# Sharing the low-part weight subtraction of the later gate slabs between the Vector engine and GpSimd

A Trainium2 kernel in raw Bass, reviewed for correctness before it was run.

## The reference

~~~python
import jax, jax.numpy as jnp
from jax import lax
import numpy as np
D_MODEL = 2048
BATCH = 1
SEQ = 1024
DEPTH = 1
D_MIX = D_MODEL
D_HGRN = D_MIX // 2
D_GLA = D_MIX - D_HGRN
HGRN_DK = 128
HGRN_HEADS = D_HGRN // HGRN_DK
HGRN_DV = D_HGRN // HGRN_HEADS
GLA_HEADS = 4
GLA_DK_TOTAL = D_GLA // 2
GLA_DK = GLA_DK_TOTAL // GLA_HEADS
GLA_DV = D_GLA // GLA_HEADS
GLA_GATE_RANK = 16
GLA_GATE_TAU = 16.0
PLE_DIM = 256
CHUNK = 64
EPS = 1e-6
IN_SPLITS = [D_HGRN, D_HGRN, D_HGRN, D_HGRN,
             GLA_DK_TOTAL, GLA_DK_TOTAL, D_GLA, D_GLA,
             GLA_GATE_RANK]
D_IN = sum(IN_SPLITS)
kernel_name = "hgrn2_gla_parallel_heads_ple"
def rms_norm(x, w):
    xf = x.astype(jnp.float32)
    y = xf * lax.rsqrt(jnp.mean(xf * xf, axis=-1, keepdims=True) + EPS)
    return (y * w.astype(jnp.float32)).astype(x.dtype)
def chunk_gated_linear_attention(q, k, v, log_g, scale):
    B, T, H, dk = q.shape
    dv = v.shape[-1]
    n = T // CHUNK
    def to_chunks(a):
        a = a.astype(jnp.float32).reshape(B, n, CHUNK, H, a.shape[-1])
        return jnp.transpose(a, (1, 0, 3, 2, 4))
    qc, kc, vc, gc = to_chunks(q * scale), to_chunks(k), to_chunks(v), to_chunks(log_g)
    causal = jnp.tril(jnp.ones((CHUNK, CHUNK), dtype=bool))[:, :, None]
    def step(S, inp):
        q_c, k_c, v_c, g_c = inp
        b = jnp.cumsum(g_c, axis=2)
        diff = b[:, :, :, None, :] - b[:, :, None, :, :]
        decay = jnp.where(causal, jnp.exp(jnp.where(causal, diff, 0.0)), 0.0)
        attn = jnp.einsum('bhik,bhjk,bhijk->bhij', q_c, k_c, decay)
        o = (jnp.einsum('bhij,bhjv->bhiv', attn, v_c)
             + jnp.einsum('bhik,bhkv->bhiv', q_c * jnp.exp(b), S))
        b_last = b[:, :, -1:, :]
        S = (jnp.exp(b_last[:, :, 0, :])[..., None] * S
             + jnp.einsum('bhjk,bhjv->bhkv', k_c * jnp.exp(b_last - b), v_c))
        return S, o
    S0 = jnp.zeros((B, H, dk, dv), jnp.float32)
    _, o = lax.scan(step, S0, (qc, kc, vc, gc))
    return jnp.transpose(o, (1, 0, 3, 2, 4)).reshape(B, T, H, dv)
def head_readout(o, norm_w, gate, n_heads, dv, dtype):
    B, T = o.shape[:2]
    o = rms_norm(o, norm_w.reshape(n_heads, dv))
    g = jax.nn.silu(gate.astype(jnp.float32)).reshape(B, T, n_heads, dv)
    return (o * g).reshape(B, T, n_heads * dv).astype(dtype)
def setup_inputs(seed: int = 0) -> dict:
    key = jax.random.key(seed)
    ks = jax.random.split(key, 16)
    f32 = jnp.float32
    nrm = lambda k, shape, s: (jax.random.normal(k, shape, f32) * s)
    gain = lambda k, shape: 1.0 + 0.02 * jax.random.normal(k, shape, f32)
    return {
        "x": jax.random.normal(ks[0], (BATCH, SEQ, D_MODEL), f32),
        "p": jax.random.normal(ks[1], (DEPTH, BATCH, SEQ, PLE_DIM), f32),
        "norm_mix_w": gain(ks[2], (DEPTH, D_MODEL)),
        "w_in": nrm(ks[3], (DEPTH, D_MODEL, D_IN), D_MODEL ** -0.5),
        "hgrn_lb": nrm(ks[4], (DEPTH + 1, D_HGRN), 0.1),
        "gla_gate_w2": nrm(ks[5], (DEPTH, GLA_GATE_RANK, GLA_DK_TOTAL), GLA_GATE_RANK ** -0.5),
        "gla_gate_b": nrm(ks[6], (DEPTH, GLA_DK_TOTAL), 0.01),
        "hgrn_norm_w": gain(ks[7], (DEPTH, D_HGRN)),
        "gla_norm_w": gain(ks[8], (DEPTH, D_GLA)),
        "w_out": nrm(ks[9], (DEPTH, D_MIX, D_MODEL), D_MIX ** -0.5),
        "ple_proj": nrm(ks[10], (DEPTH, PLE_DIM, D_MODEL), PLE_DIM ** -0.5),
        "ple_norm_w": gain(ks[11], (DEPTH, D_MODEL)),
        "ple_gate_norm_w": gain(ks[12], (DEPTH, D_MODEL)),
        "ple_gate_w": nrm(ks[13], (DEPTH, D_MODEL, D_MODEL), D_MODEL ** -0.5),
        "ple_gate_b": nrm(ks[14], (DEPTH, D_MODEL), 0.01),
        "final_norm_w": gain(ks[15], (D_MODEL,)),
    }
def reference(x, p, norm_mix_w, w_in, hgrn_lb, gla_gate_w2, gla_gate_b, hgrn_norm_w,
              gla_norm_w, w_out, ple_proj, ple_norm_w, ple_gate_norm_w, ple_gate_w,
              ple_gate_b, final_norm_w):
    B, T, _ = x.shape
    dtype = x.dtype
    lb_all = jnp.cumsum(jax.nn.softmax(hgrn_lb.astype(jnp.float32), axis=0), axis=0)
    offsets = np.cumsum(IN_SPLITS)[:-1].tolist()
    h = x
    for i in range(DEPTH):
        u = rms_norm(h, norm_mix_w[i])
        proj = u @ w_in[i]
        hq, hf, hi, hz, gq, gk, gv, gz, glr = jnp.split(proj, offsets, axis=-1)
        lb = lb_all[i]
        f = lb + (1.0 - lb) * jax.nn.sigmoid(hf.astype(jnp.float32))
        hshape = (B, T, HGRN_HEADS, HGRN_DK)
        o_h = chunk_gated_linear_attention(
            jax.nn.silu(hq.astype(jnp.float32)).reshape(hshape),
            (1.0 - f).reshape(hshape),
            hi.reshape(B, T, HGRN_HEADS, HGRN_DV),
            jnp.log(f).reshape(hshape),
            HGRN_DK ** -0.5)
        y_h = head_readout(o_h, hgrn_norm_w[i], hz, HGRN_HEADS, HGRN_DV, dtype)
        gate_logit = glr.astype(jnp.float32) @ gla_gate_w2[i].astype(jnp.float32) + gla_gate_b[i]
        log_a = jax.nn.log_sigmoid(gate_logit) / GLA_GATE_TAU
        gshape = (B, T, GLA_HEADS, GLA_DK)
        o_g = chunk_gated_linear_attention(
            gq.reshape(gshape), gk.reshape(gshape),
            gv.reshape(B, T, GLA_HEADS, GLA_DV), log_a.reshape(gshape),
            GLA_DK ** -0.5)
        y_g = head_readout(o_g, gla_norm_w[i], gz, GLA_HEADS, GLA_DV, dtype)
        y = jnp.concatenate([y_h, y_g], axis=-1) @ w_out[i]
        h = h + y.astype(dtype)
        e = rms_norm(p[i] @ ple_proj[i], ple_norm_w[i])
        gate = jax.nn.sigmoid(rms_norm(h, ple_gate_norm_w[i]) @ ple_gate_w[i] + ple_gate_b[i])
        h = h + (gate * e).astype(dtype)
    return rms_norm(h, final_norm_w)
_drawn_inputs = setup_inputs
def setup_inputs(seed=0):
    import zlib
    import numpy as np
    out = dict(_drawn_inputs(seed))
    spreads = {}
    factors = {'norm_mix_w': 3.28,
     'hgrn_lb': 8.0,
     'gla_gate_b': 30.002,
     'hgrn_norm_w': 86.989,
     'gla_norm_w': 91.462,
     'ple_norm_w': 200.0,
     'ple_gate_norm_w': 64.0,
     'ple_gate_b': 200.0,
     'final_norm_w': 20.712}
    for name, (base, spread) in spreads.items():
        noise = np.random.default_rng([zlib.crc32(name.encode()), seed]).standard_normal(out[name].shape)
        drawn = base * np.exp(spread * noise) if base else spread * noise
        out[name] = __import__('jax').numpy.asarray(drawn.astype(out[name].dtype))
    for name, factor in factors.items():
        out[name] = (out[name] * factor).astype(out[name].dtype)
    return out
~~~

## The kernel before

This version passed the check below.

Parts that the change does not touch are left out, as marked.

~~~python
from contextlib import ExitStack
import numpy as np
import concourse.bass as bass
from concourse import mybir
F32 = mybir.dt.float32
F32R = mybir.dt.float32r
U8 = mybir.dt.uint8
ALU = mybir.AluOpType
ACT = mybir.ActivationFunctionType
AX = mybir.AxisListType
P = 128
SEQ, D = 1024, 2048
KT = D // P
HALVES = 2
TH = SEQ // HALVES
C = 128
NC_ = TH // C
LEVELS = 7
NH, NG = 8, 4
HEADS = NH + NG
PLE = 256
RANK = 16
EPS = 1e-6
SCALE = float(P) ** -0.5
TAU = 16.0
LN_MIN = 1e-19
D_H = D // 2
TOKEN_TILES = 6
SLABS_H, SLABS_G = 4, 6
I_SLABS = NH * SLABS_H + NG * SLABS_G
E_SLABS, E_TILES = 2, HALVES * KT
OUT_SLABS = 28
GATE_SLABS = OUT_SLABS
SLABS = E_SLABS + HALVES * I_SLABS + OUT_SLABS + GATE_SLABS
E_SPLIT = KT - 4
def s_in(h):
    return E_SLABS + h * I_SLABS
S_OUT = E_SLABS + HALVES * I_SLABS
S_GATE = S_OUT + OUT_SLABS
HK = KT // 2
# ... lines 41 to 43 left out
OUT_TILES = [(h, c0 + c, 4 * what + c // 2, c % 2)
             for what, h, c0 in ((P2, 0, 0), (P7, 1, HK), (P4, 0, HK), (P3, 1, 0)) for c in range(HK)]
ENDS_AT = {(n, j): q for q, (h, c, n, j) in enumerate(OUT_TILES)}
FILL_NO = {0: 0, 1: 16, 2: 32, 10: 48, 11: 56, 12: 64, 13: 72, 14: 80, 4: 88, 21: 104, 22: 112, 23: 120, 20: 128, 24: 136}
GROUPS = (10, 11, 12, 13, 14)
GATE_GROUPS = (21, 22, 23, 20, 24)
T_BUFS = 4
GATE_PARTS = [(what, i) for what in (P1, P2, P6, P7, P4, P5, P3) for i in range(4)]
# ... lines 52 to 55 left out
G_TILES = [gate_tile(n, j) + (n, j) for n in range(GATE_SLABS) for j in range(2) if gate_tile(n, j)]
G_NO = {(n, j): q for q, (h, c, n, j) in enumerate(G_TILES)}
TOKEN_FIRST = HK
# ... lines 59 to 111 left out
def build(nc, x_feat, p, slabs, w_glr, w2, vec, lb_rows, masks, restart, ident_d, out, e_scratch, y_scratch, w_sums, t_sums, h_kept, h_signed, e_ready):
    with ExitStack() as ctx:
        def sb(name, shape, dt=F32):
            return ctx.enter_context(nc.sbuf_tensor(name, shape, dt))
        def sem(name):
            return ctx.enter_context(nc.semaphore(name))
# ... lines 118 to 210 left out
        def bank(name):
            return ctx.enter_context(nc.psum_tensor(name, [P, 512], F32))
# ... lines 213 to 216 left out
        N_TOK = TOKEN_TILES
        f_var, f_tok, f_tmp = small[:, 40:44], small[:, 44:48], small[:, 48:52]
        PART = TH // 2
# ... lines 220 to 223 left out
        Z_ORDER = list(range(TOKEN_FIRST + N_TOK, KT)) + list(range(TOKEN_FIRST))
# ... lines 225 to 229 left out
        ROWS_X, ROWS_E, ROWS_H, ROWS_F = (1, 2), (3, 4), (5, 6), (7, 8)
# ... lines 231 to 238 left out
        raw_loaded = [sem("raw_loaded0"), sem("raw_loaded1")]
        w_hi_ready, w_lo_ready = sem("w_hi_ready"), sem("w_lo_ready")
        act_hi_ready, act_lo_ready = sem("act_hi_ready"), sem("act_lo_ready")
        glr_ready, glrt_ready, glrw_hi = sem("glr_ready"), sem("glrt_ready"), sem("glrw_hi")
# ... lines 243 to 274 left out
        e_loaded = [sem(f"e_loaded{i}") for i in range(3)]
        early_loaded, early_stored = e_again[0:2], e_again[2:4]
        hs_ready = sem("hs_ready")
        h_out = [sem(f"h_out{i}") for i in range(6)]
        gt_copied, gt_summed = sem("gt_copied"), [sem("gt_summed0"), sem("gt_summed1")]
        t2_made, t2_stored, h_back = sem("t2_made"), sem("t2_stored"), t_in_loaded[4:8]
        gt_loaded = y_loaded[0:3]
        logit_at, early_made = sem("logit_at"), sem("early_made")
        fw_ready = sem("fw_ready")
        rows_ready, rvar_ready, ry0_ready = sem("rows_ready"), sem("rvar_ready"), sem("ry0_ready")
        xb_loaded = [sem("xb_loaded0"), sem("xb_loaded1")]
        h_sq, h_added = sem("h_sq"), sem("h_added")
        g2_sq, g2_sum, g2_ready = sem("g2_sq"), sem("g2_sum"), sem("g2_ready")
        f_scaled, out_stored = sem("f_scaled"), sem("out_stored")
        tok_ready, tok_factor, tok_scaled = sem("tok_ready"), sem("tok_factor"), sem("tok_scaled")
        diag_ready, fbc_ready = sem("diag_ready"), sem("fbc_ready")
        cols_hi, cols_lo = sem("cols_hi"), sem("cols_lo")
        z_arg, z_sig = sem("z_arg"), sem("z_sig")
        z_sum, z_sq, z_var, z_y0 = sem("z_sum"), sem("z_sq"), sem("z_var"), sem("z_y0")
        act_steps, vec_steps = sem("act_steps"), sem("vec_steps")
        def sp_no(h, i):
            return h * 3 * HEADS + i
        SIG_GATE = HALVES * (3 * NH + 2 * NG)
        def sig_no(h, i):
            return h * (3 * NH + 2 * NG) + i
        FILLS_AT = {n: [] for n in range(OUT_SLABS)}
        for k in range(HK):
            FILLS_AT[(5, 5, 5, 5, 6, 6, 7, 7)[k]].append((10, k))
            for a in (11, 12, 13, 14):
                FILLS_AT[4 * (a - 9) + k // 2].append((a, k))
            FILLS_AT[24 + k // 2].append((4, k))
        GATE_FILLS_AT = {n: [] for n in range(GATE_SLABS)}
        for k in range(HK):
            GATE_FILLS_AT[4 + k // 2].append((21, k))
            for u, a in enumerate((22, 23, 20, 24)):
                GATE_FILLS_AT[8 + 4 * u + k // 2].append((a, k))
        EARLY_AT = {n: range(HK + 3 * (n - 9), HK + 3 * (n - 9) + 3) for n in range(9, 16)}
        MADE_EARLY = range(HK, HK + 3 * len(EARLY_AT))
        BY_DMA = MADE_EARLY[:-1]
        SCALES_AT = {23: range(0, 2), 24: range(2, 5), 25: range(5, 9), 26: range(9, 13), 27: range(13, KT)}
        def tile_loaded(q):
            return e_loaded[q % 3], sum(16 if u in BY_DMA else 32 for u in range(q % 3, q + 1, 3))
        def h_added_back(q):
            return h_back[q % 4], 16 + (q - HK) // 4 * 16 + 16
        E_AT = {n: range(4 * (n - 8), 4 * (n - 8) + 4) for n in range(8, 16)}
        OUT_PAIR = t_of(S_OUT) // 2
        WIDE = 8
        out_banks = [acc[0], acc[1], tr_ps, ms_ps]
        out_free = [acc_free[0], acc_free[1], sem("tr_free"), sem("ms_free")]
        def out_place(n, j):
            return j if n < WIDE else n % 2 * 2 + j
        def out_turn(n):
            if n < WIDE:
                return OUT_PAIR + n
            return (n - WIDE) // 2 + (0 if n % 2 else OUT_PAIR + WIDE)
        def out_done(n):
            return tile_free(out_turn(n))
        def gate_place(n, j):
            return n % 2 * 2 + j
        def gate_turn(n):
            base = 10 if gate_place(n, 0) else OUT_PAIR + WIDE + 10
            return base + n // 2
        def gate_freed(n):
            return tile_free(gate_turn(n))
        def part_copied(what, c):
            n = GATE_PARTS.index((what, c // 2))
            return out_free[gate_place(n, c % 2)], gate_freed(n)
        def gate_use(a, k):
            return (22, 23, 24).index(a) * HK + k
        def gate_user(u):
            return fill_no((22, 23, 24)[u // HK], u % HK)
        def fill_no(a, k):
            return FILL_NO[a] + k + 1
        def t_place(a, k):
            return (0, 1, 4, 5, 6, 7, 0, 1)[k] if a == 10 else k % T_BUFS
        def fill_src(a, k):
            if a in GROUPS:
                return t_in[t_place(a, k)]
            if a in (20, 21):
# ... lines 354 to 371 left out
        Y_STORES = NH + NG
        block = ctx.enter_context(nc.Block())
        @block.sync
        def _(sp):
            W_OUT = E_SLABS + I_SLABS
            def load_slab(g, half=0):
                at = []
                if not isinstance(g, int):
                    at = [slabs[bass.ds(g - half * I_SLABS, 1), j, :, :].rearrange("o p n -> (o p) n") for j in range(2)]
                elif g >= S_OUT:
                    what, i = out_slab(g - S_OUT) if g < S_GATE else GATE_PARTS[g - S_GATE]
                    w0, u0 = (W_OUT, 0) if g < S_GATE else (W_OUT + KT, 4)
                    for c in (2 * i, 2 * i + 1):
                        at.append({P1: slabs[w0 + c, 0], P2: slabs[w0 + c, 1], P4: slabs[w0 + HK + c, 1],
# ... lines 386 to 389 left out
                for j in range(2):
                    sp.wait_ge(w_lo_ready, g * 2 + (j + 1))
                    sp.dma_start(w_raw[j][:, :], at[j]).then_inc(raw_loaded[j], 16)
            def load_w2(h, m):
                sp.wait_ge(hv_ready, m + (h * HEADS + NH + 1))
                sp.dma_start(w2_raw[:, :], w2[bass.ds(m + 1, 1), :, :].rearrange("o p n -> (o p) n") if not isinstance(m, int)
                             else w2[(m + 1) % NG]).then_inc(w2_loaded, 16)
            def load_x(h, q):
# ... lines 398 to 407 left out
            for j in range(2):
                sp.wait_ge(w_lo_ready, j + 1)
                sp.dma_start(w_raw[j][:, :], slabs[0, j, :, :]).then_inc(raw_loaded[j], 16)
                sp.dma_start(p_raw[j], p[j]).then_inc(p_loaded[j], 16)
            for q in range(4):
# ... lines 413 to 431 left out
            for h in range(HALVES):
# ... lines 433 to 445 left out
                for s in range(NH * SLABS_H + 2, NH * SLABS_H + 7):
                    load_slab(base + s)
                    if h and s < NH * SLABS_H + 6:
                        if s == NH * SLABS_H + 2:
                            sp.wait_ge(y_stored, HEADS * 16 + 16)
# ... lines 451 to 547 left out
            for n in range(GATE_SLABS):
# ... lines 549 to 564 left out
                if n == 9:
                    load_early(n)
                if n + 1 in EARLY_AT and n >= 9:
                    load_early(n + 1)
                for u in SCALES_AT.get(n - 1, ()):
# ... lines 570 to 573 left out
                if n == 4:
                    sp.wait_ge(copied, 2 * HK * 64)
                    sp.wait_ge(summed, 2 * HK * 64)
                if n + 3 < GATE_SLABS:
                    load_slab(S_GATE + n + 3)
            for u in SCALES_AT[GATE_SLABS - 1]:
                store_out(0, u)
            T0, T1 = TOKEN_FIRST, TOKEN_FIRST + N_TOK
# ... lines 582 to 594 left out
        def _(pool):
            for s, credit in ((w_lo_ready, 2), (acc_ready, 2), (acc_free[0], 1), (acc_free[1], 1), (out_free[2], 1), (out_free[3], 1),
                              (ls_ready, 1), (o_copied, 1), (y_ready, 1), (masked, 2), (y_stored, 16),
                              (e_added, 1)):
# ... lines 599 to 609 left out
            W_OUT = E_SLABS + I_SLABS
# ... lines 611 to 650 left out
            def load_t(a, k):
                src = {10: T1, 11: T2, 12: T3, 13: T4, 14: y_scratch[1, HK:KT]}[a]
                u = t_place(a, k)
                if a > 10:
                    pool.wait_ge(act_lo_ready, FILL_NO[a] + k + 1 - T_BUFS + (2 if a == 11 and k < 2 else 0))
                elif k == 0:
                    pool.wait_ge(kt_arg, HALVES * HEADS)
# ... lines 658 to 668 left out
                pool.wait_ge(y_stored, (HEADS + NH + c // 2) * 16 + 32)
                b21n, b22 = flat(y_scratch[0], HK + c, 2), flat(y_scratch[1], HK + c, 2)
                add_to(flat(T2, c, 2), b22).then_inc(t_summed, 16)
                add_to(flat(T3, c, 2), b22).then_inc(t_summed, 16)
                n_summed += 32
                if c == HK - 2:
                    for k in range(6, HK):
                        load_t(10, k)
                pool.wait_ge(t_summed, n_summed)
                g.dma_start(flat(T4, c, 2), flat(T2, c, 2)).then_inc(t_copied, 16)
                n_copied += 16
                pool.wait_ge(t_copied, n_copied)
                add_to(flat(T4, c, 2), b21n).then_inc(t_summed, 16)
                n_summed += 16
            pool.wait_ge(t_summed, n_summed)
            for a in GROUPS[1:]:
                for k in range(HK):
                    load_t(a, k)
            G3, G4 = t_sums[6], t_sums[7]
            added3, added4 = gt_summed
            no = {OUT_TILES[q][0:2]: q for q in range(2 * KT)}
            def hs_there(h, c):
                for q in (no[h, c], no[h, c + 1]):
                    pool.wait_ge(*tile_stored(q))
            pairs = range(0, HK, 2)
            for c in pairs:
                hs_there(1, c)
                hs_there(1, HK + c)
                pool.wait_ge(acc_ready, gate_done(3 + c // 4))
                g.dma_start(flat(G3, c, 2), flat(h_signed[1], c, 2)).then_inc(gt_copied, 16)
            pool.wait_ge(gt_copied, HK // 2 * 16)
            for c in pairs:
                pool.wait_ge(acc_ready, gate_done(5 + c // 4))
                add_to(flat(G3, c, 2), flat(h_signed[1], HK + c, 2)).then_inc(added3, 16)
            pool.wait_ge(t2_stored, HK * 16)
            for c in pairs:
                hs_there(0, HK + c)
                pool.wait_ge(acc_ready, gate_done(7 + c // 2))
                add_to(flat(G4, c, 2), flat(h_signed[0], HK + c, 2)).then_inc(added4, 16)
            for q in BY_DMA:
                h, c = G_TILES[q][0:2]
                pool.wait_ge(*tile_kept(no[h, c]))
                pool.wait_ge(g2_sum, q + 1)
                add_to(gate_at(h, c), h_kept[h, c]).then_inc(h_back[q % 4], 16)
        @block.tensor
        def _(pe):
            def passes(ps, lhs_hi, lhs_lo, rhs_hi, rhs_lo, start, stop):
                nc.tensor.matmul(ps, lhs_lo, rhs_hi, start=start, stop=False)
                nc.tensor.matmul(ps, lhs_hi, rhs_lo, start=False, stop=False)
                return nc.tensor.matmul(ps, lhs_hi, rhs_hi, start=False, stop=stop)
            def slab(g, par, pair, hooks=None, fill=None, frees=False, turned=False):
                hooks = hooks or {}
                pe.wait_ge(acc_free[par], pair + 1)
                for step in range(KT):
                    k = (step + HK) % KT if turned else step
                    if step % 8 == 0:
                        pe.wait_ge(w_hi_ready, g * 2 + (2 if turned else k // 8 + 1))
                        pe.wait_ge(w_lo_ready, g * 2 + (4 if turned else k // 8 + 3))
                    if fill is not None:
                        pe.wait_ge(act_hi_ready, fill_no(fill, k))
                        pe.wait_ge(act_lo_ready, fill_no(fill, k))
                    cols = slice((k % 8) * P, (k % 8 + 1) * P)
                    last = passes(acc[par][:, :], w_hi[par][:, k // 8, cols], w_lo[par][:, k // 8, cols],
                                  act_hi[:, k, :], act_lo[:, k, :], step == 0, step == KT - 1)
                    if step == KT - 1:
                        last.then_inc(acc_ready, 1)
                    elif frees and step % 2 == 1:
                        last.then_inc(act_free, 1)
                    if step in hooks:
                        hooks[step]()
            def out_parts(n, hooks):
                g, par, what = S_OUT + n, n % 2, out_slab(n)[0]
                place = 0 if what in (P2, P6, P4) else HK
                fill = {0: (2, 0), 4: (2, HK), 8: (10, 0), 12: (11, 0), 16: (12, 0), 20: (13, 0), 24: (14, 0)}.get(n)
                for j in range(2):
                    bank = out_banks[out_place(n, j)]
                    pe.wait_ge(out_free[out_place(n, j)], out_turn(n) + 1)
                    if n == WIDE + 1:
                        pe.wait_ge(y_ready, HALVES * HEADS + 1)
                    pe.wait_ge(w_hi_ready, g * 2 + (j + 1))
                    pe.wait_ge(w_lo_ready, g * 2 + (j + 3))
                    for k in range(HK):
                        if fill is not None and j == 0:
                            pe.wait_ge(act_hi_ready, fill_no(fill[0], fill[1] + k))
                            pe.wait_ge(act_lo_ready, fill_no(fill[0], fill[1] + k))
                        cols = slice(k * P, (k + 1) * P)
                        last = passes(bank[:, :], w_hi[par][:, j, cols], w_lo[par][:, j, cols],
                                      act_hi[:, place + k, :], act_lo[:, place + k, :],
                                      k == 0, k == HK - 1)
                        if k == HK - 1:
                            last.then_inc(acc_ready, 1)
                        elif n == OUT_SLABS - 1 and j == 1 and k % 2 == 1:
                            last.then_inc(act_free, 1)
                        if j * HK + k in hooks:
# ... lines 763 to 801 left out
            def readout(R, nb, h):
# ... lines 803 to 805 left out
                for c in range(NC_):
                    nc.tensor.matmul(so_view(nb, c), attn[:, c * C:(c + 1) * C],
                                     v_pos[:, c * nb * P:(c + 1) * nb * P], start=True, stop=h == 0 and c == 0)
                    if h or c:
                        last = nc.tensor.matmul(so_view(nb, c), qb[:, c * C:(c + 1) * C],
                                                s_in_t[:, c * nb * P:(c + 1) * nb * P], start=False, stop=True)
                last.then_inc(o_ready, 1)
            def o_transpose(R, nb, logit_no=None, glr_half=None):
                pe.wait_ge(on_ready, R + 1)
                if logit_no is not None:
                    pe.wait_ge(ls_ready, logit_no)
                if glr_half is not None:
                    pe.wait_ge(glrt_ready, glr_half + 1)
                for vb in range(nb):
# ... lines 820 to 849 left out
            def hgrn_iteration(h, n, rec_nb, first=False):
                r0 = h * HEADS + n
                R = r0 - 1
# ... lines 853 to 865 left out
            def gla_iteration(h, m, rec_nb, frees=False):
                r0 = h * HEADS + (m + NH)
                R = r0 - 1
# ... lines 869 to 881 left out
            for t in range(E_TILES):
# ... lines 883 to 885 left out
                for k in range(2):
# ... lines 887 to 889 left out
                    elif t % KT == 0 or (t == 4 and k == 1):
                        pe.wait_ge(w_hi_ready, es * 2 + (k + 1))
                        pe.wait_ge(w_lo_ready, es * 2 + (k + 3))
                    if t < 2:
                        pe.wait_ge(p_hi, 2 * h + (k + 1))
# ... lines 895 to 910 left out
            R = HALVES * HEADS - 1
# ... lines 912 to 918 left out
            def gate_parts(n, hooks):
# ... lines 920 to 922 left out
                for part in (range(2) if n == GATE_SLABS - 1 else (None,)):
                    for j in range(2):
# ... lines 925 to 927 left out
                        else:
                            pe.wait_ge(out_free[at], gate_turn(n) + 1)
                        pe.wait_ge(w_hi_ready, g * 2 + (j + 1))
                        pe.wait_ge(w_lo_ready, g * 2 + (j + 3))
                        to, toks = (out_banks[at][:, :], slice(0, TH)) if part is None else (z_ps[part][j], tokens(part))
                        for k in range(HK):
# ... lines 934 to 980 left out
        def _(act):
            st = Steps(act, act_steps, lambda: nc.scalar.copy(act_dummy[:, :], vecs[:, 0:1]))
            A = nc.scalar.activation
            act.preload_act_table_set("natural_log_exp_and_others")
            def split_weights(g, par, js=(0, 1)):
                if not isinstance(g, int):
                    act.wait_ge(acc_ready, tile_done(t_of(g - 2)))
# ... lines 988 to 991 left out
                for j in js:
                    act.wait_ge(raw_loaded[j], g * 16 + 16)
                    nc.scalar.copy(w_hi[par][:, j, :], w_raw[j][:, :]).then_inc(w_hi_ready, 1)
            def softplus(no, src, ready_sem, ready_val, bias=None):
                act.wait_ge(ready_sem, ready_val)
# ... lines 997 to 1061 left out
            def k_copy(R):
# ... lines 1063 to 1065 left out
                for c in range(NC_):
                    qk_t = ms_ps[:, c * P:(c + 1) * P]
                    ins = A(qk_t, qk_t, ACT.Copy, accum_out=diag[:, c:c + 1])
                    ins.then_inc(dg_ready, 1) if c == NC_ - 1 else st.mark(ins)
            def v_copy_feat(t, par, vb):
                act.wait_ge(acc_ready, tile_done(t))
                A(v_feat[:, vb * TH:(vb + 1) * TH], acc[par][:, :], ACT.Copy).then_inc(acc_free[par], 1)
            def v_copy(R, nb):
                act.wait_ge(vtr_ready, R + 1)
# ... lines 1075 to 1101 left out
            def hgrn_iteration(h, n, first=False):
                r0 = h * HEADS + n
                R = r0 - 1
# ... lines 1105 to 1147 left out
            def gla_iteration(h, m, rec_nb, fill=None):
                r0 = h * HEADS + (m + NH)
                R = r0 - 1
# ... lines 1151 to 1188 left out
            for h in range(HALVES):
                if h == 0:
                    split_weights(0, 0, (0,))
                else:
                    act.wait_ge(raw_loaded[1], 16)
                    nc.scalar.copy(w_hi[0][:, 1, first], w_raw[1][:, first]).then_inc(cols_hi, 1)
                    nc.scalar.copy(w_hi[0][:, 1, rest], w_raw[1][:, rest]).then_inc(w_hi_ready, 1)
                act.wait_ge(p_loaded[h], 16)
                for k in range(2):
# ... lines 1198 to 1295 left out
            R = HALVES * HEADS - 1
# ... lines 1297 to 1447 left out
        def _(vec_e):
            v = nc.vector
            st = Steps(vec_e, vec_steps, lambda: v.memset(vec_dummy[:, :], 0.0))
            def newton(r, y0, var, tmp):
# ... lines 1452 to 1457 left out
                return v.tensor_tensor(r, y0, tmp, ALU.mult)
            def low_weights(g, par, js=(0, 1)):
                for j in js:
                    vec_e.wait_ge(w_hi_ready, g * 2 + (j + 1))
                    v.tensor_tensor(w_lo[par][:, j, :], w_raw[j][:, :], w_hi[par][:, j, :].bitcast(F32),
                                    ALU.subtract).then_inc(w_lo_ready, 1)
            def row_factors(no, dst, total):
                vec_e.wait_ge(rows_ready, no)
# ... lines 1466 to 1486 left out
            def log_sigmoid(no, src):
                vec_e.wait_ge(sp_ready, no + 1)
                st.wait()
                v.scalar_tensor_tensor(out=t2, in0=src, scalar=0.0, in1=t1, op0=ALU.min, op1=ALU.subtract
                                       ).then_inc(ls_ready, 1)
            def silu(sig, dst, src, scale, par):
                vec_e.wait_ge(sig_ready, sig + 1)
                v.scalar_tensor_tensor(out=dst, in0=src, scalar=scale, in1=t2, op0=ALU.mult, op1=ALU.mult
                                       ).then_inc(acc_free[par], 1)
            def rec_begin(R):
                st.wait()
                v.tensor_tensor(kt.rearrange("p (b c n) -> p b c n", b=2, n=C), chunk_last(b_t, C),
                                b_t.rearrange("p (b c n) -> p b c n", b=2, n=C), ALU.subtract).then_inc(kt_arg, 1)
                v.tensor_tensor(qk, q_t, k_t, ALU.mult).then_inc(qk_ready, 1)
            def level_arg(R, l):
                s = 1 << l
                x, mid = x_lv[l % 3], last_lower(b_t, s)
                st.mark(v.tensor_tensor(level_keys(x, s), mid, lower_tokens(b_t, s), ALU.subtract))
                v.tensor_tensor(level_queries(x, s), upper_tokens(b_t, s), mid, ALU.subtract).then_inc(lv_arg, 1)
            def level_mul(R, l):
                vec_e.wait_ge(lv_exp, R * LEVELS + (l + 1))
# ... lines 1508 to 1628 left out
            def hgrn_iteration(h, n, rec_nb=1):
                r0 = h * HEADS + n
                R = r0 - 1
# ... lines 1632 to 1659 left out
            def gla_iteration(h, m, rec_nb, fill=None):
                r0 = h * HEADS + (m + NH)
                R = r0 - 1
# ... lines 1663 to 1684 left out
                st.wait()
                v.tensor_tensor(t2, t2, t1, ALU.subtract).then_inc(ls_ready, 1)
                vec_e.wait_ge(ls_ready, sg + 2)
                running_sums()
# ... lines 1689 to 1719 left out
            def constants():
# ... lines 1721 to 1724 left out
                v.tensor_tensor(glr_w[:, :, RANK:2 * RANK], glr_raw.rearrange("p (k n) -> p k n", n=RANK),
                                glr_w[:, :, 0:RANK].bitcast(F32), ALU.subtract).then_inc(glrw_ready, 1)
                st.mark(v.tensor_tensor(lb_t[:, 0, :], lb_sb[:, 0, :], lb_sb[:, 1, :], ALU.max))
                st.wait()
                st.mark(v.tensor_tensor(lb_t[:, 1, :], lb_sb[:, 1, :], lb_t[:, 0, :], ALU.subtract))
                st.wait()
                v.tensor_tensor(lb_t[:, 0, :], lb_sb[:, 0, :], lb_t[:, 0, :], ALU.subtract).then_inc(lb_arg, 1)
                vec_e.wait_ge(lb_exp, 1)
                st.mark(v.tensor_tensor(lb_sb[:, 0, :], lb_t[:, 0, :], lb_t[:, 1, :], ALU.add))
# ... lines 1734 to 1749 left out
            for h in range(HALVES):
                if h == 0:
                    low_weights(0, 0, (0,))
                else:
                    vec_e.wait_ge(cols_hi, 1)
                    v.tensor_tensor(w_lo[0][:, 1, first], w_raw[1][:, first], w_hi[0][:, 1, first].bitcast(F32),
                                    ALU.subtract).then_inc(cols_lo, 1)
                for k in range(2):
                    vec_e.wait_ge(p_hi, 2 * h + (k + 1))
                    a = E_SPLIT + 2 * h + k
                    v.tensor_tensor(act_lo[:, a, :], p_raw[h][:, k * TH:(k + 1) * TH],
                                    act_hi[:, a, :].bitcast(F32), ALU.subtract).then_inc(p_lo, 1)
            vec_e.wait_ge(cols_lo, 1)
            vec_e.wait_ge(w_hi_ready, 2)
            v.tensor_tensor(w_lo[0][:, 1, rest], w_raw[1][:, rest], w_hi[0][:, 1, rest].bitcast(F32),
                            ALU.subtract).then_inc(w_lo_ready, 1)
            st.wait()
            for k in range(KT):
# ... lines 1768 to 1829 left out
            def out_part(n, j):
# ... lines 1831 to 1837 left out
                if what == P6:
                    vec_e.wait_ge(out_free[out_place(n - 4, j)], out_done(n - 4))
                    v.tensor_tensor(feat[:, HK + c, :], feat[:, HK + c, :], ps, ALU.subtract).then_inc(free, 1)
                    vec_e.wait_ge(free, out_done(n))
                    st.mark(v.tensor_tensor(work[:, c, :], feat[:, HK + c, :], work[:, HK + c, :], ALU.add))
# ... lines 1843 to 1846 left out
                if what == P7:
                    v.tensor_tensor(feat[:, HK + c, :], feat[:, HK + c, :], ps, ALU.add).then_inc(u3_ready, 1)
                    vec_e.wait_ge(u3_ready, c + 1)
                    v.tensor_tensor(dst, dst, feat[:, HK + c, :], ALU.subtract).then_inc(free, 1)
                else:
                    v.tensor_tensor(dst, dst, ps, ALU.add if what == P3 else ALU.subtract).then_inc(free, 1)
            def out_end(n, j):
                if (n, j) in ENDS_AT:
# ... lines 1855 to 1864 left out
            R = HALVES * HEADS - 1
# ... lines 1866 to 1919 left out
            for k in range(HK, KT):
                if k == KT - 2:
                    low_weights(S_GATE + 1, 1, (0,))
                fill_low(4, k)
                if k == HK + 3:
                    out_part(n, 1)
                    out_end(n, 0)
            low_weights(S_GATE + 1, 1, (1,))
            out_end(n, 1)
            st.mark(v.memset(g_sum[0], 0.0))
            st.fresh()
            def g_part(n, j):
# ... lines 1932 to 1943 left out
                elif what == P6:
                    vec_e.wait_ge(*part_copied(P1, c))
                    v.tensor_tensor(feat[:, HK + c, :], ps, feat[:, HK + c, :], ALU.subtract).then_inc(free, 1)
                elif what == P7:
                    vec_e.wait_ge(out_free[gate_place(n - 4, j)], gate_freed(n - 4))
                    vec_e.wait_ge(t2_stored, HK * 16)
                    vec_e.wait_ge(act_lo_ready, fill_no(21, c))
                    v.tensor_tensor(work[:, HK + c, :], feat[:, HK + c, :], ps, ALU.subtract).then_inc(free, 1)
                elif what == P4:
                    vec_e.wait_ge(out_free[gate_place(n - 4, j)], gate_freed(n - 4))
                    vec_e.wait_ge(act_lo_ready, fill_no(20, c))
                    v.tensor_tensor(work[:, c, :], work[:, HK + c, :], ps, ALU.subtract).then_inc(free, 1)
                elif what == P5:
                    vec_e.wait_ge(out_free[gate_place(n - 4, j)], gate_freed(n - 4))
                    st.mark(v.tensor_tensor(work[:, HK + c, :], work[:, HK + c, :], ps, ALU.subtract))
                    v.tensor_tensor(feat[:, HK + c, :], ps, feat[:, HK + c, :], ALU.subtract).then_inc(free, 1)
                else:
                    vec_e.wait_ge(out_free[gate_place(n - 4, j)], gate_freed(n - 4))
# ... lines 1962 to 1969 left out
            def g_logits(n, j):
                q = G_NO[n, j]
                h, c = G_TILES[q][0:2]
                vec_e.wait_ge(out_free[gate_place(n, j)], gate_freed(n))
                st.wait()
                v.tensor_tensor(gate_at(h, c), gate_at(h, c), r_h[h], ALU.mult).then_inc(logit_at, 1)
            def g_embed(q):
                h, c = G_TILES[q][0:2]
                vec_e.wait_ge(*tile_loaded(q))
                if q not in MADE_EARLY:
                    st.mark(v.scalar_tensor_tensor(out=e_in[q % 3], in0=e_in[q % 3], scalar=g_vec[:, 3 * c + 1:3 * c + 2], in1=r_e[h],
                                                   op0=ALU.mult, op1=ALU.mult))
            def early_embed(n):
                vec_e.wait_ge(early_loaded[n % 2], HALVES * KT // 4 * 16 + ((n - 9) // 2 + 1) * 3 * 16)
                for i in range(3):
                    h, c = G_TILES[EARLY_AT[n][i]][0:2]
                    t = early[n % 2][i]
                    v.scalar_tensor_tensor(out=t, in0=t, scalar=g_vec[:, 3 * c + 1:3 * c + 2], in1=r_e[h],
                                           op0=ALU.mult, op1=ALU.mult).then_inc(early_made, 1)
            def g_sum_up(q):
                h, c = G_TILES[q][0:2]
                vec_e.wait_ge(sig_ready, SIG_GATE + q + 1)
                st.wait()
                if q in BY_DMA:
                    v.tensor_tensor(gate_at(h, c), e_in[q % 3], gate_at(h, c), ALU.mult).then_inc(g2_sum, 1)
                    return
                st.mark(v.tensor_tensor(e_in[q % 3], e_in[q % 3], gate_at(h, c), ALU.mult))
                st.wait()
                v.tensor_tensor(gate_at(h, c), h_in[q % 3], e_in[q % 3], ALU.add).then_inc(g2_sum, 1)
            def g_add(q):
                h = G_TILES[q][0]
                vec_e.wait_ge(g2_sq, q + 1)
                v.tensor_tensor(g_sum[h], g_sum[h], sq[q % 2], ALU.add).then_inc(g2_ready, 1)
                vec_e.wait_ge(g2_ready, q + 1)
            def f_scale(n):
                v.scalar_tensor_tensor(out=gate_at(0, n), in0=gate_at(0, n), scalar=g_vec[:, 3 * n + 2:3 * n + 3], in1=f_r[0],
                                       op0=ALU.mult, op1=ALU.mult).then_inc(f_scaled, 1)
            LAST = len(G_TILES) - 1
            for n in range(GATE_SLABS):
                before = [G_NO[n - 1, j] for j in range(2)] if (n - 1, 0) in G_NO else []
                if n + 1 < GATE_SLABS and n:
                    low_weights(S_GATE + n + 1, (n + 1) % 2, (0,))
                if before:
                    g_sum_up(before[1])
                if n + 1 < GATE_SLABS and n:
                    low_weights(S_GATE + n + 1, (n + 1) % 2, (1,))
                if (n - 2, 1) in G_NO:
                    g_add(G_NO[n - 2, 1])
                if n == 2:
                    row_factors(ROWS_H[1], r_h[1], h_sum[1])
                    st.mark(v.memset(g_sum[1], 0.0))
                    st.wait()
                elif n == 22:
                    row_factors(ROWS_F[0], f_r[0], g_sum[0])
                for a, k in GATE_FILLS_AT[n]:
                    fill_low(a, k)
                if n < 4:
                    t2_make(2 * n)
                    t2_make(2 * n + 1)
                if n < GATE_SLABS - 1:
                    g_part(n, 0)
                    if (n, 0) in G_NO:
                        g_logits(n, 0)
                        g_embed(G_NO[n, 0])
                        g_sum_up(G_NO[n, 0])
                    if n in EARLY_AT:
                        early_embed(n)
                    for u in SCALES_AT.get(n, ()):
                        f_scale(u)
                    g_part(n, 1)
                    if (n, 1) in G_NO:
                        g_logits(n, 1)
                        g_embed(G_NO[n, 1])
                    if before:
                        g_add(before[0])
                    st.fresh()
            for j in range(2):
                g_embed(LAST - 1 + j)
            g_add(LAST - 3)
            g_add(LAST - 2)
            for u in SCALES_AT[GATE_SLABS - 1]:
                f_scale(u)
            def z_product(part, j):
                c = HK - 2 + j
                x = feat[:, HK + c, tokens(part)]
                vec_e.wait_ge(acc_ready, gate_done(GATE_SLABS - 1, 0) + 2 * part + j)
                vec_e.wait_ge(out_free[gate_place(GATE_SLABS - 5, j)], gate_freed(GATE_SLABS - 5))
                st.mark(v.tensor_tensor(x, x, z_ps[part][j], ALU.add))
                st.wait()
# ... lines 2059 to 2110 left out
def kernel(**inputs):
# ... lines 2112 to 2149 left out
    aps = [nc.dram_tensor(f"in_{k}", v.shape, mybir.dt.from_np(v.dtype), kind="ExternalInput").ap() for k, v in arrays.items()]
    out = nc.dram_tensor("out", (HALVES, KT, P, TH), F32, kind="ExternalOutput").ap()
    e_scratch = nc.dram_tensor("e_scratch", (E_TILES, P, TH), F32, kind="Internal").ap()
    y_scratch = nc.dram_tensor("y_scratch", (HALVES, KT, P, TH), F32, kind="Internal").ap()
    w_sums = nc.dram_tensor("w_sums", (8, KT // 2, P, 1024), F32, kind="Internal").ap()
    t_sums = nc.dram_tensor("t_sums", (8, KT // 2, P, TH), F32, kind="Internal").ap()
    h_kept = nc.dram_tensor("h_kept", (HALVES, KT, P, TH), F32, kind="Internal").ap()
    h_signed = nc.dram_tensor("h_signed", (HALVES, KT, P, TH), F32, kind="Internal").ap()
    e_ready = nc.dram_tensor("e_ready", (E_TILES, P, TH), F32, kind="Internal").ap()
# ... lines 2159 to 2165 left out
~~~

## The change

In the gate product, the Vector engine computes the low part of every weight slab, `w_raw - w_hi`, in two halves per slab. From gate slab 17 on, the second half moves to GpSimd, which at that point mainly issues the accumulating DMAs that add `h_kept` back. Both engines keep counting on `w_lo_ready`, and waits on each side keep the increments in the old order. The PE and the slab loads can therefore keep their existing thresholds.

~~~diff
--- before.py
+++ after.py
@@ -310,8 +310,9 @@
                 GATE_FILLS_AT[8 + 4 * u + k // 2].append((a, k))
         EARLY_AT = {n: range(HK + 3 * (n - 9), HK + 3 * (n - 9) + 3) for n in range(9, 16)}
         MADE_EARLY = range(HK, HK + 3 * len(EARLY_AT))
         BY_DMA = MADE_EARLY[:-1]
+        POOL_LOW = range(17, GATE_SLABS)
         SCALES_AT = {23: range(0, 2), 24: range(2, 5), 25: range(5, 9), 26: range(9, 13), 27: range(13, KT)}
         def tile_loaded(q):
             return e_loaded[q % 3], sum(16 if u in BY_DMA else 32 for u in range(q % 3, q + 1, 3))
         def h_added_back(q):
@@ -704,10 +705,18 @@
             for c in pairs:
                 hs_there(0, HK + c)
                 pool.wait_ge(acc_ready, gate_done(7 + c // 2))
                 add_to(flat(G4, c, 2), flat(h_signed[0], HK + c, 2)).then_inc(added4, 16)
+            low_done = POOL_LOW[0]
             for q in BY_DMA:
-                h, c = G_TILES[q][0:2]
+                h, c, n = G_TILES[q][0:3]
+                while low_done < min(n + 2, GATE_SLABS):
+                    g_no, par = S_GATE + low_done, low_done % 2
+                    pool.wait_ge(w_hi_ready, g_no * 2 + 2)
+                    pool.wait_ge(w_lo_ready, g_no * 2 + 3)
+                    g.tensor_tensor(w_lo[par][:, 1, :], w_raw[1][:, :], w_hi[par][:, 1, :].bitcast(F32),
+                                    ALU.subtract).then_inc(w_lo_ready, 1)
+                    low_done += 1
                 pool.wait_ge(*tile_kept(no[h, c]))
                 pool.wait_ge(g2_sum, q + 1)
                 add_to(gate_at(h, c), h_kept[h, c]).then_inc(h_back[q % 4], 16)
         @block.tensor
@@ -2007,12 +2016,14 @@
             LAST = len(G_TILES) - 1
             for n in range(GATE_SLABS):
                 before = [G_NO[n - 1, j] for j in range(2)] if (n - 1, 0) in G_NO else []
                 if n + 1 < GATE_SLABS and n:
+                    if n in POOL_LOW:
+                        vec_e.wait_ge(w_lo_ready, (S_GATE + n) * 2 + 4)
                     low_weights(S_GATE + n + 1, (n + 1) % 2, (0,))
                 if before:
                     g_sum_up(before[1])
-                if n + 1 < GATE_SLABS and n:
+                if n + 1 < GATE_SLABS and n and n + 1 not in POOL_LOW:
                     low_weights(S_GATE + n + 1, (n + 1) % 2, (1,))
                 if (n - 2, 1) in G_NO:
                     g_add(G_NO[n - 2, 1])
                 if n == 2:
~~~

## The check

The check is the build for the chip, then a run in the instruction-level simulator with its race detector on. The run must end, and the outputs must be finite and agree with the reference within bounds. The ways it can end:

A. it passes
B. a data race: two accesses to the same memory (SBUF, PSUM or DRAM) that nothing orders, a PSUM bank conflict among them
C. a semaphore race: a wait that different increments can meet, or an increment or clear that is not ordered with a wait and can change what the wait sees
D. deadlock or hang: instructions wait on each other for ever, whether the build finds the cycle, the simulator stops, or the run times out
E. NaN or inf turns up in an output or on the way
F. wrong values: finite, but they differ from the reference by more than the check allows
G. a read of memory that was never written or still holds another tile's data, or an access out of bounds
H. the build refuses the kernel: no space, an operand or instruction that the hardware rules do not allow, or a check of the builder such as low-precision accumulation
I. the chip stops the program with an error

## The review, before the run

**Count on `w_lo_ready`.** The Pool block gives a credit of 2. Slab g then brings the count to 2g+3 after half 0 and to 2g+4 after half 1. The PE waits for `g * 2 + (j + 3)`, and the reload of `w_raw[j]` waits for `g * 2 + (j + 1)`. Every half of every slab must therefore be counted exactly once, in order.

**Order of the two incrementing engines.** Pool waits for `g_no * 2 + 3`, which is the Vector engine's half 0 of the same slab. The Vector engine waits for `(S_GATE + n) * 2 + 4` before half 0 of slab n+1. At the handover, slab 16 half 1 (at n = 15) and slab 17 half 0 (at n = 16) are both on the Vector engine, in program order. The increments alternate strictly, so there is no semaphore race.

**Buffers.**
- `w_raw[1]`: DMA → `raw_loaded` → ACT → `w_hi_ready` → Pool orders the load before the read. The next load waits for Pool's increment. Safe.
- `w_lo[par][:, 1, :]`: ACT's split of slab g waits until the PE has finished slab g-2. Pool waits for that split, so its write follows the PE's old reads. Safe.
- `w_hi[par]`: Pool reads it before the PE can pass, and ACT overwrites it only after the PE has finished. Safe.
- Shapes and dtypes copy those of `low_weights`. No PSUM operand is involved, so the rule that GpSimd cannot access PSUM does not bar it. A float32r output on this engine is a small build risk.

**Waiting inside the loop.** Slab 17 is made before Pool's first wait on `g2_sum`. Slab 18 needs q = 9 summed. The Vector engine does that at n = 17 after half 0 of slab 18, and that step needs only slab 17 from Pool. The same pattern repeats for each n, with no cycle visible in the code shown.

**Does Pool cover every slab it took over?** This is the place that deserves the least trust. `POOL_LOW = range(17, GATE_SLABS)` is 17 to 27, which is 11 halves. The Vector engine skips exactly these through `n + 1 not in POOL_LOW`. Pool makes them only inside `for q in BY_DMA`, as far as `min(n + 2, GATE_SLABS)`, which means up to slab n+1 for the tile's n.

`MADE_EARLY` is `range(8, 29)`, so `BY_DMA = MADE_EARLY[:-1]` is q = 8 to 27.

The definition of `gate_tile` is left out, but the end of the Vector code fixes the numbering. After the loop come `g_embed(LAST - 1 + j)`, for slab 27, and `g_add(LAST - 3)` and `g_add(LAST - 2)`, for slab 26. With 32 tiles, `LAST` is 31. Slab 27 then holds q = 30 and 31, slab 26 holds 28 and 29, and slab 25 holds 26 and 27.

The trips are:
- q = 8 (n = 16) makes slab 17.
- q = 10 (n = 17) makes slab 18.
- The pattern continues, one slab for each n.
- q = 26 (n = 25) has the limit min(27, 28) = 27 and makes slab 26.
- q = 27 (n = 25) makes nothing.

The loop ends with `low_done == 27`. Nothing after it makes half 1 of slab 27. Pool has made 10 of the 11 halves.

**Consequence.** `S_GATE` is 2 + 112 + 28 = 142, so gate slab 27 is g = 169. The Vector engine's half 0 at n = 26 takes `w_lo_ready` to 341. In `gate_parts` for the last slab, the PE waits for `g * 2 + (j + 3)` = 342 at j = 1. No increment is left, so the PE stops there.

The Vector engine's `z_product` then waits on `acc_ready` for products that never come, and the final output stalls. No stale `w_lo` reaches a result, because the wait blocks the PE first.

**Numerics.** It is the same fp32 subtraction, so no change is expected before the stall.

A 1%, B 1%, C 2%, D 92%, E 0%, F 1%, G 0%, H 3%, I 0%.

Forecast: D.

## The result

The version deadlocked.

~~~text
DeadlockException: Deadlock detected!
simulate(): machine quiescent with 41 timeline(s) still parked — deadlock:
  core 0 I-12615: parked on SemWait { wait: SyncWait { sync_type: semaphore, id: 244, ant_name: Some("z_arg"), wait_mode: sem_ge_imm, wait_value: Some(2), wait_reg: None }, receive_overhead_ns: 8 }
  core 0 I-12617: parked on DeviceAcquire { device: Engine { engine: Activation, component: WAIT_STAGE }, role: OTHER, parts: DeviceParts { mask: 65535, mode: 0 } }
  core 0 I-1573: parked on SemWait { wait: SyncWait { sync_type: semaphore, id: 235, ant_name: Some("f_scaled"), wait_mode: sem_ge_imm, wait_value: Some(18), wait_reg: None }, receive_overhead_ns: 0 }
  core 0 I-16770: parked on SemWait { wait: SyncWait { sync_type: semaphore, id: 144, ant_name: Some("acc_ready"), wait_mode: sem_ge_imm, wait_value: Some(258), wait_reg: None }, receive_overhead_ns: 11 }
  core 0 I-16866: parked on SemWait { wait: SyncWait { sync_type: semaphore, id: 96, ant_name: Some("barrier_Pool_Activation_PE_DVE_SP_gather"), wait_mode: sem_ge_imm, wait_value: Some(4), wait_reg: None }, receive_overhead_ns: 8 }
  core 0 I-9690: parked on DeviceAcquire { device: Engine { engine: PE, component: WAIT_STAGE }, role: OTHER, parts: DeviceParts { mask: 65535, mode: 0 } }
  core 0 I-9690: parked on SemWait { wait: SyncWait { sync_type: semaphore, id: 117, ant_name: Some("w_lo_ready"), wait_mode: sem_ge_imm, wait_value: Some(342), wait_reg: None }, receive_overhead_ns: 29 }
  core 0 I-9691: parked on DeviceAcquire { device: Engine { engine: PE, component: WAIT_STAGE }, role: OTHER, parts: DeviceParts { mask: 65535, mode: 0 } }
  core 0 I-9692: parked on DeviceAcquire { device: Engine { engine: PE, component: WAIT_STAGE }, role: OTHER, parts: DeviceParts { mask: 65535, mode: 0 } }
  core 0 I-9693: parked on DeviceAcquire { device: Engine { engine: PE, component: WAIT_STAGE }, role: OTHER, parts: DeviceParts { mask: 65535, mode: 0 } }
  core 0 I-9694: parked on DeviceAcquire { device: Engine { engine: PE, component: WAIT_STAGE }, role: OTHER, parts: DeviceParts { mask: 65535, mode: 0 } }
  core 0 I-9695: parked on DeviceAcquire { device: Engine { engine: PE, component: WAIT_STAGE }, role: OTHER, parts: DeviceParts { mask: 65535, mode: 0 } }
  core 0 I-9696: parked on DeviceAcquire { device: Engine { engine: PE, component: WAIT_STAGE }, role: OTHER, parts: DeviceParts { mask: 65535, mode: 0 } }
  core 0 I-9697: parked on DeviceAcquire { device: Engine { engine: PE, component: WAIT_STAGE }, role: OTHER, parts: DeviceParts { mask: 65535, mode: 0 } }
[cut]
~~~

## The repair

A later version passed the same check. Against the failing version:

~~~diff
--- before.py
+++ after.py
@@ -700,31 +700,31 @@
             pool.wait_ge(gt_copied, HK // 2 * 16)
             for c in pairs:
                 pool.wait_ge(acc_ready, gate_done(5 + c // 4))
                 add_to(flat(G3, c, 2), flat(h_signed[1], HK + c, 2)).then_inc(added3, 16)
             pool.wait_ge(t2_stored, HK * 16)
             for c in pairs:
                 hs_there(0, HK + c)
                 pool.wait_ge(acc_ready, gate_done(7 + c // 2))
                 add_to(flat(G4, c, 2), flat(h_signed[0], HK + c, 2)).then_inc(added4, 16)
-            low_done = POOL_LOW[0]
+            def second_low(n):
+                pool.wait_ge(w_hi_ready, (S_GATE + n) * 2 + 2)
+                pool.wait_ge(w_lo_ready, (S_GATE + n) * 2 + 3)
+                g.tensor_tensor(w_lo[n % 2][:, 1, :], w_raw[1][:, :], w_hi[n % 2][:, 1, :].bitcast(F32),
+                                ALU.subtract).then_inc(w_lo_ready, 1)
             for q in BY_DMA:
-                h, c, n = G_TILES[q][0:3]
-                while low_done < min(n + 2, GATE_SLABS):
-                    g_no, par = S_GATE + low_done, low_done % 2
-                    pool.wait_ge(w_hi_ready, g_no * 2 + 2)
-                    pool.wait_ge(w_lo_ready, g_no * 2 + 3)
-                    g.tensor_tensor(w_lo[par][:, 1, :], w_raw[1][:, :], w_hi[par][:, 1, :].bitcast(F32),
-                                    ALU.subtract).then_inc(w_lo_ready, 1)
-                    low_done += 1
+                h, c, n, j = G_TILES[q]
+                if j == 0:
+                    second_low(n + 1)
                 pool.wait_ge(*tile_kept(no[h, c]))
                 pool.wait_ge(g2_sum, q + 1)
                 add_to(gate_at(h, c), h_kept[h, c]).then_inc(h_back[q % 4], 16)
+            second_low(GATE_SLABS - 1)
         @block.tensor
         def _(pe):
             def passes(ps, lhs_hi, lhs_lo, rhs_hi, rhs_lo, start, stop):
                 nc.tensor.matmul(ps, lhs_lo, rhs_hi, start=start, stop=False)
                 nc.tensor.matmul(ps, lhs_hi, rhs_lo, start=False, stop=False)
                 return nc.tensor.matmul(ps, lhs_hi, rhs_hi, start=False, stop=stop)
             def slab(g, par, pair, hooks=None, fill=None, frees=False, turned=False):
                 hooks = hooks or {}
                 pe.wait_ge(acc_free[par], pair + 1)
~~~

## Which parts matter

Each of these was run through the same check:

- only the part of the repair at lines 709 to 718 (from `low_done = POOL_LOW[0]`) of the failing version: deadlocked, as before

## Why

**The fault.** The change gives a group of half-slabs to GpSimd, but the loop that is to make them stops one slab short.

`POOL_LOW = range(17, GATE_SLABS)` is slabs 17 to 27, eleven halves. The Vector engine drops half 1 of exactly these through `n + 1 not in POOL_LOW`. GpSimd makes them only inside `for q in BY_DMA:`, and in each trip only while `low_done < min(n + 2, GATE_SLABS)`, so up to slab n + 1 for the tile's slab n.

`MADE_EARLY` is `range(8, 29)`, since `EARLY_AT` has seven entries of three. `BY_DMA = MADE_EARLY[:-1]` ends at q = 27. `gate_tile` is left out, but the tail of the Vector code fixes the slabs: `g_embed(LAST - 1 + j)` handles slab 27's two tiles. With 32 tiles, `LAST` is 31, so slab 27 holds tiles 30 and 31, slab 26 holds 28 and 29, and slab 25 holds 26 and 27.

- q = 8, in slab 16, makes half 1 of slab 17.
- Each first tile of a slab makes one more. q = 26, in slab 25, has the limit 27 and makes slab 26.
- q = 27 has the same limit and makes nothing. The loop ends with `low_done` at 27.

Ten halves are made and eleven were given up. The code shown has no other increment of `w_lo_ready` for half 1 of slab 27.

**From there to the message.** `S_GATE` is 2 + 112 + 28 = 142, so slab 27 has g = 169. The Vector engine's half 0, at n = 26, takes `w_lo_ready` to 2 * 169 + 3 = 341. The PE then reaches the last slab and passes its j = 0 wait, which asks for 341. At j = 1, `pe.wait_ge(w_lo_ready, g * 2 + (j + 3))` asks for 342. That is the value in the report, on I-9690, whose other line names the PE.

In code order the missing increment would belong at the end of the Pool block, and nothing is there. This is a producer that does not exist, not a cycle of waits. The waits on `acc_ready` 258, `z_arg` 2 and `f_scaled` 18 fit engines held up behind the PE. The report does not name the engine of the barrier wait (I-16866, value 4). If the other four stops belong to the other four engines, it is GpSimd, finished and waiting for the rest.

**The repair.** The cure is `second_low(GATE_SLABS - 1)` after the loop. It supplies the eleventh half behind the same two waits, now 340 on `w_hi_ready` and 341 on `w_lo_ready`. This adds the missing work and does not merely silence the check: the low weights are really computed before the PE is released.

It brings no new cycle. Before it, GpSimd waits for tile 27's `g2_sum`. The Vector engine gives that at n = 26, after half 0 of slab 27. The wait printed there on GpSimd's work is for slab 26's half, which GpSimd makes at q = 26, before it waits for tile 27.

The rest of the repair, `def second_low(n)` and `if j == 0: second_low(n + 1)`, issues the same ten halves at the same places as the `while` loop did. The run of that part alone agrees with this: it still deadlocked. It matters only in that it defines the function which the last line calls.

A smaller repair would be `POOL_LOW = range(17, GATE_SLABS - 1)`, which leaves slab 27's second half to the Vector engine (not run).

## On a chip

It would hang on a chip as well: the PE waits for a semaphore value that no instruction ever produces, so the run would end in a timeout. This rests on the code and on the Trainium skill's page "Debugging Trainium Hangs", which lists unsatisfiable semaphore waits among the causes of kernel-level hangs; no chip run is shown.

## The review in hindsight

The review was right, and the run confirms it to the number. The step that decided it was to ask whether GpSimd covers every slab it took over, and to work out the last trips instead of trusting the pattern: "q = 26 (n = 25) has the limit min(27, 28) = 27 and makes slab 26", then "The loop ends with `low_done == 27`." Ten halves against eleven gave the wait for 342, which is the report's `wait_value: Some(342)` on `w_lo_ready`.

The numbering of tiles to slabs was not visible in `gate_tile`. The review recovered it from `g_embed(LAST - 1 + j)` and `g_add(LAST - 3)` at the end of the Vector code, a sound inference that the run supports.

One phrase could be sharper: `z_product` is said to wait for "products that never come". That holds from part 0's j = 1 product on; part 0's j = 0 product does not depend on the missing half, since its `w_lo_ready` wait asks for 341. This does not affect the verdict.

## What to carry to other kernels

When work moves from one engine to another, list the items the old owner skips and the items the new owner makes, and compare the two sets at both ends. If the new owner's loop runs over something else, such as tiles instead of slabs, work out its last trip with real indices: a `min(...)` cap at the full count proves nothing if the loop variable never gets that high. Then match the highest value any wait asks of the shared semaphore with the total of its increments; here 342 was asked and 341 given.
